# A change to a kernel

A Trainium2 kernel in Tile for eight cores. Each change is traced through the code before it is run; then its result is given, and at the end why.

## The inputs

From the reference program:

~~~python
D_MODEL = 2048
BATCH = 1
SEQ = 256
DEPTH = 1
CHUNK = 64
Q_BLOCK = 128
POOL_WINDOWS = (2, 4, 8, 16)
POOL_GROUPS = 4
POOL_WIDTH = D_MODEL // 2
POOL_GROUP_DIM = POOL_WIDTH // POOL_GROUPS
N_HEADS = 8
HEAD_DIM = D_MODEL // 32
V_DIM = 2 * HEAD_DIM
QK_WIDTH = N_HEADS * 2 * HEAD_DIM
ATTN_WIDTH = N_HEADS * V_DIM
N_BRANCHES = 2
IN_COLS = POOL_WIDTH + 2 * QK_WIDTH + ATTN_WIDTH + N_BRANCHES * D_MODEL
NUM_BUCKETS = 32
MAX_DISTANCE = 128
PEER_HEADS = 8
N_KEYS = 128
N_EXPERTS = N_KEYS * N_KEYS
PEER_KEY_DIM = 256
PEER_HALF = PEER_KEY_DIM // 2
PEER_TOPK = 16
PEER_TOKEN_BLOCK = 128
PLE_DIM = 256
ALPHA = (2 * DEPTH) ** 0.25
BETA = (8 * DEPTH) ** -0.25
LN_EPS = 1e-5
MASK_VALUE = -1e30
kernel_name = "hybrid_pool_diffattn_peer_deepnorm"
_drawn_inputs = setup_float32
def setup_float32(seed: int = 0) -> dict:
    key = jax.random.key(0)
    ks = jax.random.split(key, 32)
    f32 = jnp.float32
    nrm = lambda k, shape, s: jax.random.normal(k, shape, f32) * s
    L, D = DEPTH, D_MODEL
    return {
        "x": nrm(ks[0], (BATCH, SEQ, D), 1.0),
        "p": nrm(ks[1], (DEPTH, BATCH, SEQ, PLE_DIM), 1.0),
        "ln_in_g": 1.0 + nrm(ks[2], (D,), 0.02),
        "ln_in_b": nrm(ks[3], (D,), 0.02),
        "w_in": nrm(ks[4], (L, D, IN_COLS), D ** -0.5),
        "pool_grp_w": nrm(ks[5], (L, POOL_GROUPS, POOL_GROUP_DIM, POOL_GROUP_DIM), POOL_GROUP_DIM ** -0.5),
        "pool_scale": 1.0 + nrm(ks[6], (L, POOL_WIDTH), 0.1),
        "lambda_q1": nrm(ks[7], (L, HEAD_DIM), 0.1),
        "lambda_k1": nrm(ks[8], (L, HEAD_DIM), 0.1),
        "lambda_q2": nrm(ks[9], (L, HEAD_DIM), 0.1),
        "lambda_k2": nrm(ks[10], (L, HEAD_DIM), 0.1),
        "subln_g": 1.0 + nrm(ks[11], (L, V_DIM), 0.02),
        "w_branch_pool": nrm(ks[12], (L, POOL_WIDTH, D), POOL_WIDTH ** -0.5 * BETA),
        "w_branch_attn": nrm(ks[13], (L, ATTN_WIDTH, D), ATTN_WIDTH ** -0.5 * BETA),
        "gate_b": nrm(ks[14], (L, N_BRANCHES, D), 0.1),
        "w_out": nrm(ks[15], (L, D, D), D ** -0.5 * BETA),
        "ln1_g": 1.0 + nrm(ks[16], (L, D), 0.02),
        "ln1_b": nrm(ks[17], (L, D), 0.02),
        "peer_wq": nrm(ks[18], (L, D, PEER_HEADS * PEER_KEY_DIM), D ** -0.5),
        "peer_keys1": nrm(ks[19], (L, N_KEYS, PEER_HALF), PEER_HALF ** -0.5),
        "peer_keys2": nrm(ks[20], (L, N_KEYS, PEER_HALF), PEER_HALF ** -0.5),
        "peer_u": nrm(ks[21], (L, N_EXPERTS, D), D ** -0.5),
        "peer_v": nrm(ks[22], (L, N_EXPERTS, D), BETA),
        "ple_w": nrm(ks[23], (L, PLE_DIM, D), PLE_DIM ** -0.5 * BETA),
        "ple_gate_w": nrm(ks[24], (L, D, D), D ** -0.5),
        "ln2_g": 1.0 + nrm(ks[25], (L, D), 0.02),
        "ln2_b": nrm(ks[26], (L, D), 0.02),
        "rel_bias": nrm(ks[27], (NUM_BUCKETS, N_HEADS), 0.5),
    }
def setup_float32(seed=0):
    import zlib
    import numpy as np
    out = dict(_drawn_inputs(seed))
    spreads = {}
    factors = {'lambda_k1': 187.576,
     'lambda_q2': 5.488,
     'lambda_k2': 8.0,
     'subln_g': 4.167,
     'ln2_g': 20.352,
     'ln2_b': 21.593,
     'lambda_q1': 27.642}
    for name, (base, spread) in spreads.items():
        noise = np.random.default_rng([zlib.crc32(name.encode()), seed]).standard_normal(out[name].shape)
        drawn = base * np.exp(spread * noise) if base else spread * noise
        out[name] = __import__('jax').numpy.asarray(drawn.astype(out[name].dtype))
    for name, factor in factors.items():
        out[name] = (out[name] * factor).astype(out[name].dtype)
    return out
def setup_inputs():
    return {k: jnp.asarray(v).astype(jnp.bfloat16) for k, v in setup_float32(0).items()}
~~~

## The kernel

This version passes the check below.

~~~python
from collections import deque
import numpy as np
import concourse.bass as bass
from concourse import mybir
BF = mybir.dt.bfloat16
F32 = mybir.dt.float32
U32 = mybir.dt.uint32
OP = mybir.AluOpType
ACT = mybir.ActivationFunctionType
AX = mybir.AxisListType
ALPHA = 2.0 ** 0.25
DEPTH = 3
YP = ((0, 6), (6, 12), (12, 16))
FP = ((0, 6), (6, 10), (10, 14), (14, 16))
EPS = 1e-5
ALL8 = ("core_a", "core_b", "hbm")
BUCKET_STARTS = [0, 1, 2, 3, 4, 5, 6, 7, 8, 12, 16, 23, 32, 46, 64, 91]
WINDOWS = (2, 4, 8, 16)
def input_shard_spec():
    return {
        "w_branch_pool": (None, None, ALL8),
        "w_branch_attn": (None, None, ALL8),
        "gate_b": (None, None, ALL8),
        "w_out": (None, ALL8, None),
        "peer_wq": (None, None, ALL8),
        "peer_u": (None, ALL8, None),
        "peer_v": (None, ALL8, None),
        "ple_w": (None, None, ALL8),
        "ple_gate_w": (None, None, ALL8),
        "rel_bias": (None, ALL8),
    }
def _constants():
    import ml_dtypes
    bf = ml_dtypes.bfloat16
    ident = np.eye(128, dtype=np.float32)
    flip = ident[:, ::-1]
    iota = np.tile(np.arange(128, dtype=np.float32)[None, :], (128, 1))
    misc = np.concatenate([ident, flip, iota], axis=1).astype(bf)
    rel = np.arange(512) - 255
    n = np.abs(rel)
    bucket = np.searchsorted(np.array(BUCKET_STARTS), n, side="right") - 1 + 16 * (rel > 0)
    onehot = (np.arange(32)[:, None] == bucket[None, :]).astype(bf)
    t = np.arange(256)
    pool = np.zeros((8, 256, 256), np.float32)
    for c in range(8):
        w = WINDOWS[c // 2]
        cnt = np.minimum(t + 1, w).astype(np.float32)
        inside = (t[:, None] <= t[None, :]) & (t[:, None] > t[None, :] - w)
        pool[c] = inside / cnt[None, :] - np.eye(256)
    return misc, onehot, pool.astype(bf)
def kernel(tc, ins, outs):
    nc = tc.nc
    misc_np, onehot_np, pool_np = _constants()
    misc_d = nc.inline_tensor(misc_np, name="c_misc")
    onehot_d = nc.inline_tensor(onehot_np, name="c_onehot")
    pool_d = nc.inline_tensor(pool_np, name="c_pool")
    pid = nc.sync.partition_id()
    K = 1024
    with (
        tc.sbuf_pool(name="big", bufs=1) as big,
        tc.sbuf_pool(name="small", bufs=1) as small,
        tc.psum_pool(name="pacc", bufs=4) as pacc,
        tc.psum_pool(name="ptr", bufs=2) as ptr,
        tc.psum_pool(name="psm", bufs=2) as psm,
        tc.tile_pool(name="dram", bufs=1, space=bass.MemoryType.DRAM) as dram,
        tc.manual_schedule(),
    ):
        def at(kb, shape, dt, name):
            return big.tile(shape, dt, name=name, offset=int(kb * K))
        def acc():
            return pacc.tile([128, 512], F32, name="acc")
        def tr():
            return ptr.tile([128, 1024], BF, name="tr")
        def sm():
            return psm.tile([128, 512], F32, name="sm")
        queue = []
        def load(out, in_):
            d = nc.sync.dma_start(out=out, in_=in_)
            if len(queue) >= DEPTH:
                tc.add_manual_dep(
                    d.ins, queue[-DEPTH].ins.name,
                    mybir.DependencyInfo(mybir.DependencyClass.Sync, mybir.DependencyReason.DATA),
                    reason="bounded load queue",
                )
            queue.append(d)
        fillers = deque()
        def pump(ns):
            while fillers and ns > 0:
                cost, emit = fillers.popleft()
                emit()
                ns -= cost
        uT = at(0, [128, 16, 2048], BF, "uT")
        win = at(64, [128, 16, 1024], BF, "win")
        xt = at(96, [128, 2, 2048], BF, "xt")
        xh = at(104, [128, 2, 2048], BF, "xh")
        xnT = at(178, [128, 16, 256], BF, "xnT")
        mixg = at(128, [128, 8, 256], BF, "mixg")
        ypT = at(186, [128, 8, 256], BF, "ypT")
        yag = at(132, [128, 8, 256], BF, "yag")
        wbp = at(96, [128, 8, 256], BF, "wbp")
        wba = at(100, [128, 8, 256], BF, "wba")
        wout = at(104, [128, 2, 2048], BF, "wout")
        grpw = at(190, [128, 8, 256], BF, "grpw")
        ident = small.tile([128, 384], BF, name="ident")
        idt = ident[:, 0:128]
        flip = ident[:, 128:256]
        iota = ident[:, 256:384]
        Pm = at(120, [128, 2, 256], BF, "Pm")
        xs = ins["x"]
        for t in range(2):
            for hf in range(2):
                load(
                    xt[:, t, hf * 1024:(hf + 1) * 1024],
                    xs[0, t * 128:(t + 1) * 128, hf * 1024:(hf + 1) * 1024],
                )
        nc.scalar.dma_start(out=ident[:], in_=misc_d[:, :])
        rows_a = small.tile([32, 128], BF, name="rows_a")
        for i, nm in enumerate(("ln_in_g", "ln_in_b")):
            nc.scalar.dma_start(
                out=rows_a[16 * i:16 * i + 16, :], in_=ins[nm][:].flatten().rearrange("(c p) -> c p", p=128)
            )
        oh_b = at(199.25, [32, 512], BF, "oh_b")
        nc.scalar.dma_start(out=oh_b[:], in_=onehot_d[:, :])
        rb = small.tile([32, 1], BF, name="rb")
        nc.scalar.dma_start(out=rb[:], in_=ins["rel_bias"][:, :], allow_slow_non_contiguous=True)
        rows = at(198, [128, 128], BF, "rows")
        nc.gpsimd.memset(rows[:], 0.0)
        for i, nm in enumerate(("ln1_g", "ln1_b", "ln2_g", "ln2_b")):
            nc.scalar.dma_start(
                out=rows[32 + 16 * i:48 + 16 * i, :], in_=ins[nm][:].flatten().rearrange("(c p) -> c p", p=128)
            )
        nc.scalar.dma_start(
            out=rows[96:104, :], in_=ins["pool_scale"][0, :].flatten().rearrange("(c p) -> c p", p=128)
        )
        nc.scalar.dma_start(
            out=rows[104:108, :], in_=ins["gate_b"][0, :, :].rearrange("b (c p) -> (b c) p", p=128)
        )
        nc.scalar.dma_start(out=rows[108:109, :], in_=ins["subln_g"][0:1, :])
        lam_in = at(198.25, [128, 4, 64], BF, "lam_in")
        for i, nm in enumerate(("lambda_q1", "lambda_k1", "lambda_q2", "lambda_k2")):
            nc.scalar.dma_start(out=lam_in[:, i, :], in_=ins[nm][0, :].flatten().partition_broadcast(128))
        w3 = ins["w_in"][0, :, :].rearrange("(c p) n -> p c n", p=128)
        for c0 in range(0, 16, 8):
            for dst, src in ((256, 1024), (384, 2048), (128, 3072), (0, 0)):
                load(win[:, c0:c0 + 8, dst:dst + 128], w3[:, c0:c0 + 8, bass.ds(pid * 128 + src, 128)])
        pid_a = nc.scalar.partition_id()
        nc.scalar.dma_start(
            out=Pm[:], in_=pool_d[bass.ds(pid_a, 1), :, :].rearrange("o (t p) n -> p (o t) n", p=128)
        )
        nc.scalar.preload_act_table(ACT.Exp)
        eps_c = small.tile([128, 1], F32, name="eps_c")
        nc.gpsimd.memset(eps_c[:], EPS)
        mhalf = small.tile([128, 1], F32, name="mhalf")
        nc.gpsimd.memset(mhalf[:], -0.5)
        ones_f = small.tile([128, 128], F32, name="ones_f")
        nc.gpsimd.memset(ones_f[:], 1.0 / 2048.0)
        cols_ap = tr()
        nc.tensor.transpose(cols_ap[:, 0:32], rows_a[:], idt[0:32, 0:32])
        cols_a = small.tile([128, 32], F32, name="cols_a")
        nc.vector.tensor_copy(cols_a[:], cols_ap[:, 0:32])
        g_in, b_in = cols_a[:, 0:16], cols_a[:, 16:32]
        def rsqrt(out, in_, eps, n):
            nc.gpsimd.tensor_scalar(in_, in_, eps, None, OP.add)
            nc.gpsimd.tensor_tensor(out, in_, mhalf[0:n, :], OP.pow)
        st = [at(201.75 + t / 8, [128, 4, 6], F32, f"st{t}") for t in range(2)]
        mv = small.tile([128, 2, 2], F32, name="mv")
        rstd = small.tile([128, 2], F32, name="rstd")
        warm = sm()
        for j in range(10):
            nc.tensor.matmul(warm[:, :], xt[:, 0, 0:128], xt[:, 0, 0:512], start=True, stop=True)
        for t in range(2):
            for j in range(4):
                nc.vector.bn_stats(st[t][:, j, :], xt[:, t, j * 512:(j + 1) * 512])
            nc.vector.bn_aggr(mv[:, t, :], st[t][:])
            rsqrt(rstd[:, t:t + 1], mv[:, t, 1:2], EPS, 128)
        for t in range(2):
            nc.vector.tensor_scalar(
                xh[:, t, :], xt[:, t, :], mv[:, t, 0:1], rstd[:, t:t + 1], OP.subtract, OP.mult
            )
        for c2 in range(4):
            tp = tr()
            for c in range(4):
                for t in range(2):
                    nc.tensor.transpose(
                        tp[:, c * 256 + t * 128:c * 256 + t * 128 + 128],
                        xh[:, t, (c2 * 4 + c) * 128:(c2 * 4 + c + 1) * 128],
                        idt,
                    )
            for c in range(4):
                k = c2 * 4 + c
                if c % 2 == 0:
                    nc.vector.tensor_scalar(
                        xnT[:, k, :], tp[:, c * 256:(c + 1) * 256], g_in[:, k:k + 1], b_in[:, k:k + 1], OP.mult, OP.add
                    )
                else:
                    nc.scalar.activation(
                        xnT[:, k, :], tp[:, c * 256:(c + 1) * 256], ACT.Identity,
                        bias=b_in[:, k:k + 1], scale=g_in[:, k:k + 1],
                    )
        bv_p = sm()
        nc.tensor.matmul(bv_p[0:1, :], rb[:], oh_b[:], start=True, stop=True)
        bv = at(200.25, [1, 512], BF, "bv")
        nc.scalar.copy(bv[:], bv_p[0:1, :])
        bv_d = dram.tile([512], BF, name="bv_d")
        nc.scalar.dma_start(out=bv_d[:].unsqueeze(0), in_=bv[:])
        biasH = at(121, [128, 2, 256], BF, "biasH")
        for t in range(2):
            src = bv_d[:]
            hank = bass.AP(tensor=src.tensor, offset=src.offset + 128 - 128 * t, ap=[[1, 128], [1, 256 if t else 128]])
            nc.scalar.dma_start(out=biasH[:, t, 0:(256 if t else 128)], in_=hank)
        for dst, src in ((512, 4096), (768, 6144)):
            for c0 in range(0, 16, 8):
                load(win[:, c0:c0 + 8, dst:dst + 256], w3[:, c0:c0 + 8, bass.ds(pid * 256 + src, 256)])
        xo = at(186, [32, 2048], BF, "xo")
        load(xo[:], xs[0, bass.ds(pid * 32, 32), :])
        sto = small.tile([32, 4, 6], F32, name="sto")
        agb = small.tile([128, 32], F32, name="agb")
        u3 = ins["peer_u"][0].rearrange("(e p) d -> e p d", p=128)
        uraw = {}
        def load_u(e, kb):
            uraw[e] = at(kb, [128, 2048], BF, f"ur{e}")
            load(uraw[e][:], u3[e])
        halves = []
        def flip_u(e):
            for h in range(2):
                box = {}
                def one(k, h=h, box=box):
                    if k == 0:
                        box["tp"] = tr()
                    tp = box["tp"]
                    nc.tensor.transpose(
                        tp[:, k * 128:(k + 1) * 128], uraw[e][:, (h * 8 + k) * 128:(h * 8 + k + 1) * 128], idt
                    )
                    if k == 7:
                        dst = uT[:, h * 8:h * 8 + 8, e * 128:(e + 1) * 128]
                        src = tp[:].rearrange("p (k e) -> p k e", k=8)
                        if len(halves) % 5 in (0, 2, 4):
                            nc.vector.tensor_copy(dst, src)
                        else:
                            nc.scalar.copy(dst, src)
                        halves.append(e)
                for k in range(8):
                    fillers.append((66, lambda k=k, one=one: one(k)))
        load(grpw[:], ins["pool_grp_w"][0].rearrange("g (k p) n -> p (g k) n", p=128))
        load(wbp[:], ins["w_branch_pool"][0].rearrange("(c p) n -> p c n", p=128))
        load(wba[:], ins["w_branch_attn"][0].rearrange("(c p) n -> p c n", p=128))
        wo3 = ins["w_out"][0].rearrange("(c p) n -> p c n", p=128)
        wout_loaded = []
        gt = at(126, [128, 4, 256], BF, "gt")
        gates_done = []
        def gate(j):
            box = {}
            def one(k):
                if k == 0:
                    box["p"] = acc()
                g_p = box["p"]
                nc.tensor.matmul(
                    g_p[:, 0:256], win[:, k, 512 + j * 128:640 + j * 128], xnT[:, k, :], start=k == 0, stop=k == 15
                )
                if k == 15:
                    gates_done.append(j)
                    nc.scalar.activation(gt[:, j, :], g_p[:, 0:256], ACT.Tanh, bias=hgb[:, j:j + 1], scale=0.5)
            for k in range(16):
                fillers.append((131, lambda k=k: one(k)))
        env = {}
        def small_setup():
            cols_p = tr()
            nc.tensor.transpose(cols_p[:, 0:128], rows[:], idt)
            cols = small.tile([128, 128], F32, name="cols")
            nc.vector.tensor_copy(cols[:], cols_p[:, 0:128])
            g1, b1 = cols[:, 32:48], cols[:, 48:64]
            g2 = cols[:, 64:80]
            hgb = small.tile([128, 4], F32, name="hgb")
            nc.vector.tensor_scalar(hgb[:], cols[:, 104:108], 0.5, None, OP.mult)
            subg = small.tile([128, 1], F32, name="subg")
            nc.vector.tensor_scalar(subg[:], cols[:, 108:109], 0.8 * 128.0 ** 0.5, None, OP.mult)
            lprod = at(198.75, [128, 2, 64], F32, "lprod")
            for i in range(2):
                nc.vector.tensor_tensor(lprod[:, i, :], lam_in[:, 2 * i, :], lam_in[:, 2 * i + 1, :], OP.mult)
            lsum = small.tile([128, 2], F32, name="lsum")
            nc.vector.reduce_sum(lsum[:], lprod[:], AX.X)
            lexp = small.tile([128, 2], F32, name="lexp")
            nc.scalar.activation(lexp[:], lsum[:], ACT.Exp)
            nlam = small.tile([128, 1], F32, name="nlam")
            nc.vector.scalar_tensor_tensor(
                nlam[:], lexp[:, 1:2], -0.2, lexp[:, 0:1], OP.add, OP.subtract
            )
            nc.vector.memset(biasH[64:128, 0, 64:128], -1e30)
            nc.vector.memset(biasH[64:128, 1, 192:256], -1e30)
            env.update(cols=cols, g1=g1, b1=b1, g2=g2, hgb=hgb, subg=subg, nlam=nlam)
        a_xv = [acc() for _ in range(2)]
        a_qk = [acc() for _ in range(2)]
        for k in range(16):
            if k == 8:
                small_setup()
            for t in range(2):
                nc.tensor.matmul(
                    a_xv[t][:, 0:256], xnT[:, k, t * 128:(t + 1) * 128], win[:, k, 0:256],
                    start=k == 0, stop=k == 15,
                )
            for j in range(2):
                nc.tensor.matmul(
                    a_qk[j][:, 0:256], win[:, k, 256 + 128 * j:384 + 128 * j], xnT[:, k, :],
                    start=k == 0, stop=k == 15,
                )
        cols, g1, b1, g2, hgb, subg, nlam = (
            env[n] for n in ("cols", "g1", "b1", "g2", "hgb", "subg", "nlam")
        )
        xv = at(122, [128, 2, 256], BF, "xv")
        qkT = at(123, [128, 2, 256], BF, "qkT")
        nc.vector.tensor_scalar(qkT[:, 0, :], a_qk[0][:, 0:256], 0.125, None, OP.mult)
        nc.scalar.copy(qkT[:, 1, :], a_qk[1][:, 0:256])
        nc.vector.tensor_copy(xv[:, 0, :], a_xv[0][:, 0:256])
        nc.scalar.copy(xv[:, 1, :], a_xv[1][:, 0:256])
        yaT = at(124.5, [128, 256], BF, "yaT")
        ys = [at(194 + b / 2, [128, 8, e - b, 32], BF, f"ys{b}") for b, e in YP]
        yr = [at(136 + b / 2, [128, 8, e - b, 32], BF, f"yr{b}") for b, e in YP]
        x1g = [at(144 + 4 * i, [128, 8, 8, 32], BF, f"x1g{i}") for i in range(2)]
        x1s = at(123, [128, 16, 32], BF, "x1s")
        def x1(k):
            return x1g[k // 8][:, :, k % 8, :]
        sk = at(131, [16, 8, 96], BF, "sk")
        rk = at(177, [128, 96], BF, "rk")
        er = at(176, [128, 8, 64], BF, "er")
        Gs = at(186, [128, 8, 16, 32], BF, "Gs")
        Gr = at(152, [128, 8, 16, 32], BF, "Gr")
        fs = [at(186 + b / 2, [128, 8, e - b, 32], BF, f"fs{b}") for b, e in FP]
        fr = [at(160 + b / 2, [128, 8, e - b, 32], BF, f"fr{b}") for b, e in FP]
        zo = at(132, [128, 512], BF, "zo")
        og = [at(168 + 4 * i, [128, 8, 256], BF, f"og{i}") for i in range(2)]
        shared = [mixg, yag, *yr, *x1g, rk, er, Gr, *fr, *og]
        with tc.collective(
            replica_groups=[list(range(8))], shared_outs=[s[:] for s in shared], sems=len(shared)
        ) as cc:
            sems = iter(cc.sems)
            def send(out, in_, **kw):
                s = next(sems)
                inc = cc.remote_dma_broadcast_einops(out[:], in_, remote_sem=s, **kw)
                cc.wait_inc(s, inc, acquire=[out[:]])
            nmx = small.tile([128, 2, 2], F32, name="nmx")
            zs = small.tile([128, 2, 2], F32, name="zs")
            prs = [at(196 + 2 * t, [128, 2, 256], F32, f"pr{t}") for t in range(2)]
            aa = at(194, [128, 2, 256], BF, "aa")
            aT = at(125, [128, 2, 256], BF, "aT")
            load(wout[:], wo3)
            load_u(0, 112)
            load_u(1, 116)
            for j in range(4):
                gate(j)
            fillers.append((1, lambda: [load_u(e, 64 + 4 * (e - 4)) for e in range(4, 12)]))
            for e in range(2):
                flip_u(e)
            fillers.append((0, lambda: load_u(2, 112)))
            fillers.append((0, lambda: load_u(3, 116)))
            scs = []
            for t in range(2):
                km = 128 * (t + 1)
                sc = [acc(), acc()]
                scs.append(sc)
                for a in range(2):
                    nc.tensor.matmul(
                        sc[a][:, 0:km], flip, biasH[:, t, 0:km], start=True, stop=False
                    )
                    nc.tensor.matmul(
                        sc[a][:, 0:km], qkT[64 * a:64 * a + 64, 0, t * 128:(t + 1) * 128],
                        qkT[64 * a:64 * a + 64, 1, 0:km], start=False, stop=True,
                    )
            mix = at(124, [128, 256], BF, "mix")
            mx_p = sm()
            for t in range(2):
                nc.tensor.matmul(mx_p[:, 0:256], xv[:, t, 0:128], Pm[:, t, :], start=t == 0, stop=t == 1)
            nc.scalar.copy(mix[:], mx_p[:, 0:256])
            send(mixg, mix[:], repeat="R p f -> S p R f")
            aT_p = sm()[:].bitcast(BF)
            kms = (128, 256)
            for t in range(2):
                mx = small.tile([128, 2], F32, name=f"mx{t}")
                for a in range(2):
                    nc.vector.reduce_max(mx[:, a:a + 1], scs[t][a][:, 0:kms[t]], AX.X)
                nc.vector.tensor_scalar(nmx[:, t, :], mx[:], -1.0, None, OP.mult)
                for a in range(2):
                    nc.scalar.activation(
                        prs[t][:, a, 0:kms[t]], scs[t][a][:, 0:kms[t]], ACT.Exp, bias=nmx[:, t, a:a + 1],
                        accum_out=zs[:, t, a:a + 1],
                    )
            for t in range(2):
                km, pr = kms[t], prs[t]
                rz = small.tile([128, 2], F32, name=f"rz{t}")
                nc.vector.reciprocal(rz[:], zs[:, t, :])
                rl = small.tile([128, 1], F32, name=f"rl{t}")
                nc.vector.tensor_tensor(rl[:], rz[:, 1:2], nlam[:], OP.mult)
                nc.vector.tensor_scalar(pr[:, 1, 0:km], pr[:, 1, 0:km], rl[:], None, OP.mult)
                nc.vector.scalar_tensor_tensor(
                    aa[:, t, 0:km], pr[:, 0, 0:km], rz[:, 0:1], pr[:, 1, 0:km], OP.mult, OP.add
                )
                pump(2100 if t == 0 else 500)
                for kt in range(t + 1):
                    nc.tensor.transpose(
                        aT_p[:, kt * 256 + t * 128:kt * 256 + t * 128 + 128], aa[:, t, kt * 128:(kt + 1) * 128], idt
                    )
                nc.vector.tensor_copy(
                    aT[:, 0:t + 1, t * 128:(t + 1) * 128],
                    aT_p[:, 0:512].rearrange("p (k q) -> p k q", k=2)[:, 0:t + 1, t * 128:(t + 1) * 128],
                )
            yT_p = sm()[:].bitcast(BF)
            yns = []
            for t in range(2):
                if t == 1:
                    pump(400)
                o_p = acc()
                for kt in range(t + 1):
                    nc.tensor.matmul(
                        o_p[:, 0:128], aT[:, kt, t * 128:(t + 1) * 128], xv[:, kt, 128:256],
                        start=kt == 0, stop=kt == t,
                    )
                sq = at(195.5, [128, 128], F32, "sq")
                ms = small.tile([128, 1], F32, name=f"ms{t}")
                nc.scalar.activation(sq[:], o_p[:, 0:128], ACT.Square, accum_out=ms[:])
                ra = small.tile([128, 1], F32, name=f"ra{t}")
                rsqrt(ra[:], ms[:], 128.0 * EPS, 128)
                yn = at(195 + t * 0.25, [128, 128], BF, f"yn{t}")
                yns.append((yn, o_p, ra))
            for t in range(2):
                yn, o_p, ra = yns[t]
                nc.vector.tensor_scalar(yn[:], o_p[:, 0:128], ra[:], None, OP.mult)
            pump(1300)
            for t in range(2):
                nc.tensor.transpose(yT_p[:, t * 128:(t + 1) * 128], yns[t][0][:], idt)
            nc.vector.tensor_scalar(yaT[:], yT_p[:, 0:256], subg[:], None, OP.mult)
            send(yag, yaT[:], repeat="R p f -> S p R f")
            for j in range(4):
                nc.vector.bn_stats(sto[:, j, :], xo[:, j * 512:(j + 1) * 512])
            nc.vector.tensor_scalar(agb[:], cols_a[:], ALPHA, None, OP.mult)
            so = small.tile([32, 4], F32, name="so")
            nc.vector.bn_aggr(so[:, 0:2], sto[:])
            rsqrt(so[:, 1:2], so[:, 1:2], EPS, 32)
            dgo = at(201, [32, 2, 32], F32, "dgo")
            for i in range(2):
                nc.vector.tensor_scalar(dgo[:, i, :], ident[0:32, 0:32], so[:, i:i + 1], 2048.0, OP.mult, OP.mult)
            xo_p = tr()
            for k in range(16):
                nc.tensor.transpose(xo_p[:, k * 32:(k + 1) * 32], xo[:, k * 128:(k + 1) * 128], ident[0:32, 0:32])
            while len(gates_done) < 4:
                pump(1)
            pump(1)
            for j2 in range(4):
                yp_p = acc()
                for o in range(2):
                    j = 2 * j2 + o
                    for kk in range(2):
                        nc.tensor.matmul(
                            yp_p[:, o * 256:(o + 1) * 256], grpw[:, 2 * j2 + kk, o * 128:(o + 1) * 128],
                            mixg[:, 2 * j2 + kk, :], start=kk == 0, stop=kk == 1,
                        )
                for o in range(2):
                    j = 2 * j2 + o
                    if o:
                        nc.scalar.activation(
                            ypT[:, j, :], yp_p[:, o * 256:(o + 1) * 256], ACT.Copy, scale=cols[:, 96 + j:97 + j]
                        )
                    else:
                        nc.vector.tensor_scalar(
                            ypT[:, j, :], yp_p[:, o * 256:(o + 1) * 256], cols[:, 96 + j:97 + j], None, OP.mult
                        )
            nc.scalar.preload_act_table(ACT.Sqrt)
            for e in range(2, 12):
                flip_u(e)
            m0 = at(120, [128, 2, 256], F32, "m0")
            m1 = at(196, [128, 2, 256], F32, "m1")
            mb = at(122, [128, 2, 256], BF, "mb")
            bp_p = acc()
            for o in range(2):
                for k in range(8):
                    nc.tensor.matmul(
                        bp_p[:, o * 256:(o + 1) * 256], wbp[:, k, o * 128:(o + 1) * 128], ypT[:, k, :],
                        start=k == 0, stop=k == 7,
                    )
            for o in range(2):
                nc.vector.scalar_tensor_tensor(
                    m0[:, o, :], gt[:, o, :], 1.0, bp_p[:, o * 256:(o + 1) * 256], OP.add, OP.mult
                )
            xno = at(202, [128, 16, 32], F32, "xno")
            bc_p = sm()
            nc.tensor.matmul(
                bc_p[:, 0:64], ones_f[0:32, :], dgo[:].rearrange("p a b -> p (a b)"), start=True, stop=True
            )
            bco = at(201.25, [128, 2, 32], F32, "bco")
            nc.vector.tensor_copy(bco[:].rearrange("p a b -> p (a b)"), bc_p[:, 0:64])
            def b16(ap):
                return ap.unsqueeze(1).to_broadcast([128, 16, 32])
            def c32(ap):
                return ap.unsqueeze(2).to_broadcast([128, 16, 32])
            nc.vector.tensor_tensor(
                xno[:], xo_p[:, 0:512].rearrange("p (k t) -> p k t", k=16), b16(bco[:, 0, :]), OP.subtract
            )
            nc.vector.tensor_tensor(xno[:], xno[:], b16(bco[:, 1, :]), OP.mult)
            nc.vector.tensor_tensor(xno[:], xno[:], c32(agb[:, 0:16]), OP.mult)
            nc.vector.tensor_tensor(xno[:], xno[:], c32(agb[:, 16:32]), OP.add)
            pump(300)
            ba_ps = [acc(), acc()]
            for o in range(2):
                ba_p = ba_ps[o]
                for k in range(8):
                    nc.tensor.matmul(
                        ba_p[:, 0:256], wba[:, k, o * 128:(o + 1) * 128], yag[:, k, :],
                        start=k == 0, stop=k == 7,
                    )
                nc.vector.scalar_tensor_tensor(
                    m1[:, o, :], gt[:, 2 + o, :], 1.0, ba_p[:, 0:256], OP.add, OP.mult
                )
                nc.vector.tensor_tensor(mb[:, o, :], m0[:, o, :], m1[:, o, :], OP.add)
            pump(1000)
            x1own = at(96, [128, 16, 32], F32, "x1own")
            pstA = at(124, [128, 16, 2, 32], F32, "pst")
            for p4, (b, e) in enumerate(YP):
                for h2 in range((e - b) // 2):
                    y_p = acc()
                    for o in range(2):
                        k = b + h2 * 2 + o
                        for kk in range(2):
                            nc.tensor.matmul(
                                y_p[:, o * 256:(o + 1) * 256], wout[:, kk, k * 128:(k + 1) * 128], mb[:, kk, :],
                                start=kk == 0, stop=kk == 1,
                            )
                    dst = ys[p4][:, :, 2 * h2:2 * h2 + 2, :].rearrange("p s k t -> p k s t")
                    src = y_p[:].rearrange("p (k s t) -> p k s t", k=2, s=8)
                    if h2 % 2 == 0:
                        nc.scalar.activation(dst, src, ACT.Copy, scale=0.5)
                    else:
                        nc.vector.tensor_scalar(dst, src, 0.5, None, OP.mult)
                send(yr[p4], ys[p4][:], rearrange="R p S k t -> S p R k t")
            def norm(nm, recv, pieces, res, pst, kb, gaps):
                t_p = sm()
                done = []
                for piece, (b, e), gap in zip(recv, pieces, gaps):
                    n = e - b
                    pump(gap)
                    s_p = sm()
                    for r in range(8):
                        nc.tensor.matmul(
                            s_p[:, 0:32 * n], idt, piece[:, r, :, :].rearrange("p k t -> p (k t)"),
                            start=r == 0, stop=r == 7,
                        )
                    nc.vector.tensor_tensor(
                        pst[:, b:e, 0, :], s_p[:, 0:32 * n].rearrange("p (k t) -> p k t", k=n), res[:, b:e, :], OP.add
                    )
                    nc.scalar.activation(pst[:, b:e, 1, :], pst[:, b:e, 0, :], ACT.Square)
                    if e == 16:
                        pump(500)
                    done.extend(range(b, e))
                    for k in done if e == 16 else ():
                        nc.tensor.matmul(
                            t_p[:, 0:64], ones_f[:], pst[:, k, :, :].rearrange("p a t -> p (a t)"),
                            start=k == 0, stop=k == 15,
                        )
                mur = at(kb, [128, 2, 32], F32, f"mur{nm}")
                nc.vector.tensor_copy(mur[:, 0, :], t_p[:, 0:32])
                m2 = at(kb + 0.25, [128, 32], F32, f"m2{nm}")
                nc.vector.tensor_tensor(m2[:], mur[:, 0, :], mur[:, 0, :], OP.mult)
                nc.vector.scalar_tensor_tensor(m2[:], t_p[:, 32:64], EPS, m2[:], OP.add, OP.subtract)
                nc.scalar.activation(m2[:], m2[:], ACT.Sqrt)
                nc.vector.reciprocal(mur[:, 1, :], m2[:])
                return mur
            def bk(ap, n=8):
                return ap.unsqueeze(1).to_broadcast([128, n, 32])
            mur = norm("a", yr, YP, xno, pstA, 195.5, (1500, 500, 1500))
            xc = at(120, [128, 16, 32], F32, "xc")
            for i in range(2):
                h = slice(8 * i, 8 * i + 8)
                nc.vector.tensor_tensor(xc[:, h, :], pstA[:, h, 0, :], bk(mur[:, 0, :]), OP.subtract)
                nc.vector.tensor_tensor(xc[:, h, :], xc[:, h, :], bk(mur[:, 1, :]), OP.mult)
                nc.vector.tensor_tensor(
                    xc[:, h, :], xc[:, h, :], g1[:, h].unsqueeze(2).to_broadcast([128, 8, 32]), OP.mult
                )
                nc.vector.tensor_tensor(
                    x1s[:, h, :], xc[:, h, :], b1[:, h].unsqueeze(2).to_broadcast([128, 8, 32]), OP.add
                )
                send(x1g[i], x1s[:, h, :], repeat="R p k t -> S p R k t")
            nc.vector.tensor_tensor(x1own[:], xc[:], b1.unsqueeze(2).to_broadcast([128, 16, 32]), OP.add)
            base = at(141, [128, 16, 32], F32, "base")
            nc.vector.tensor_scalar(base[:], x1own[:], ALPHA, None, OP.mult)
            nc.scalar.preload_act_table(ACT.Exp)
            wq = at(186, [128, 16, 256], BF, "wq")
            load(wq[:], ins["peer_wq"][0].rearrange("(c p) n -> p c n", p=128))
            load_u(12, 112)
            load_u(13, 116)
            for e in (12, 13):
                flip_u(e)
            plg = at(178, [128, 16, 256], BF, "plg")
            load(plg[:], ins["ple_gate_w"][0].rearrange("(c p) n -> p c n", p=128))
            plw = at(202, [128, 2, 256], BF, "plw")
            load(plw[:], ins["ple_w"][0].rearrange("(c p) n -> p c n", p=128))
            pn = at(123, [128, 2, 256], BF, "pn")
            load(pn[:], ins["p"][0, 0].rearrange("(t p) n -> p t n", p=128))
            kn = at(124, [128, 2, 128], BF, "kn")
            load(kn[:, 0, :], ins["peer_keys1"][0])
            load(kn[:, 1, :], ins["peer_keys2"][0])
            kT = at(177.25, [128, 2, 128], BF, "kT")
            pT = at(203, [128, 2, 256], BF, "pT")
            pump(7000)
            load_u(14, 64)
            load_u(15, 68)
            for e in (14, 15):
                flip_u(e)
            tp = tr()
            for i in range(2):
                nc.tensor.transpose(tp[:, i * 128:(i + 1) * 128], kn[:, i, :], idt)
                for t in range(2):
                    nc.tensor.transpose(
                        tp[:, 256 + i * 256 + t * 128:384 + i * 256 + t * 128], pn[:, t, i * 128:(i + 1) * 128], idt
                    )
            nc.vector.tensor_copy(kT[:].rearrange("p a b -> p (a b)"), tp[:, 0:256])
            nc.vector.tensor_copy(pT[:].rearrange("p a b -> p (a b)"), tp[:, 256:768])
            hg = at(194, [128, 16, 256], BF, "hg")
            hbox = {}
            def expert(e):
                while halves.count(e) < 2:
                    pump(1)
                if e % 2 == 0:
                    hbox["p"] = acc()
                h_p = hbox["p"]
                o = e % 2
                for k in range(16):
                    nc.tensor.matmul(
                        h_p[:, o * 256:(o + 1) * 256], uT[:, k, e * 128:(e + 1) * 128], x1(k),
                        start=k == 0, stop=k == 15,
                    )
                if o:
                    nc.scalar.activation(
                        hg[:, e - 1:e + 1, :].rearrange("p a b -> p (a b)"), h_p[:], ACT.Gelu
                    )
            vv = [None] * 16
            v3 = ins["peer_v"][0].rearrange("(e p) d -> e p d", p=128)
            def load_v(*order):
                for e in order:
                    ve_ = at(64 + 4 * e, [128, 2048], BF, f"v{e}")
                    load(ve_[:], v3[e])
                    vv[e] = ve_
            qT = at(143, [128, 2, 256], BF, "qT")
            qL = at(135, [128, 2, 256], BF, "qL")
            for i in range(2):
                q_p = acc()
                for k in range(16):
                    nc.tensor.matmul(
                        q_p[:, 0:256], wq[:, k, i * 128:(i + 1) * 128], x1(k),
                        start=k == 0, stop=k == 15,
                    )
                nc.scalar.copy(qT[:, i, :], q_p[:, 0:256])
                nc.vector.tensor_tensor(qL[:, i, :], q_p[:, 0:256], qT[:, i, :], OP.subtract)
            load_v(8, 9, 2, 3, 4, 5, 6, 7, 12, 13, 14, 15)
            expert(0)
            pks = []
            for t in range(2):
                s_p = sm()
                for i in range(2):
                    for qq in (qT, qL):
                        nc.tensor.matmul(
                            s_p[:, i * 128:(i + 1) * 128], qq[:, i, t * 128:(t + 1) * 128], kT[:, i, :],
                            start=qq is qT, stop=qq is qL,
                        )
                s = at(128 + 4 * t, [128, 2, 128], F32, f"s_sb{t}")
                nc.scalar.copy(s[:].rearrange("p a b -> p (a b)"), s_p[:, 0:256])
                v16 = at(133 + (0 + 832 * t) / K, [128, 2, 16], F32, f"v16{t}")
                i16 = at(133 + (128 + 832 * t) / K, [128, 2, 16], U32, f"i16{t}")
                for i in range(2):
                    nc.vector.max(v16[:, i, 0:8], s[:, i, :])
                    nc.vector.max_index(i16[:, i, 0:8], v16[:, i, 0:8], s[:, i, :])
                    nc.vector.match_replace(s[:, i, :], v16[:, i, 0:8], s[:, i, :], -3e38)
                    nc.vector.max(v16[:, i, 8:16], s[:, i, :])
                    nc.vector.max_index(i16[:, i, 8:16], v16[:, i, 8:16], s[:, i, :])
                cand = at(129, [128, 16, 16], F32, "cand")
                nc.vector.tensor_tensor(
                    cand[:], v16[:, 0, :].unsqueeze(2).to_broadcast([128, 16, 16]),
                    v16[:, 1, :].unsqueeze(1).to_broadcast([128, 16, 16]), OP.add,
                )
                cf = cand[:].rearrange("p a b -> p (a b)")
                cv = at(133 + (256 + 832 * t) / K, [128, 16], F32, f"cv{t}")
                ci = at(133 + (320 + 832 * t) / K, [128, 16], U32, f"ci{t}")
                nc.vector.max(cv[:, 0:8], cf)
                nc.vector.max_index(ci[:, 0:8], cv[:, 0:8], cf)
                nc.vector.match_replace(cf, cv[:, 0:8], cf, -3e38)
                nc.vector.max(cv[:, 8:16], cf)
                nc.vector.max_index(ci[:, 8:16], cv[:, 8:16], cf)
                ncm = small.tile([128, 1], F32, name=f"ncm{t}")
                nc.vector.tensor_scalar(ncm[:], cv[:, 0:1], -1.0, None, OP.mult)
                ex = at(133 + (384 + 832 * t) / K, [128, 16], F32, f"ex{t}")
                z = small.tile([128, 1], F32, name=f"z{t}")
                nc.scalar.activation(ex[:], cv[:], ACT.Exp, bias=ncm[:], accum_out=z[:])
                rzz = small.tile([128, 1], F32, name=f"rzz{t}")
                nc.vector.reciprocal(rzz[:], z[:])
                pk = at(133 + (448 + 832 * t) / K, [128, 3, 16], BF, f"pk{t}")
                nc.vector.tensor_scalar(pk[:, 2, :], ex[:], rzz[:], None, OP.mult)
                ab = at(133 + (576 + 832 * t) / K, [128, 2, 16], U32, f"ab{t}")
                nc.vector.tensor_scalar(ab[:, 0, :], ci[:], 4, None, OP.logical_shift_right)
                nc.vector.tensor_scalar(ab[:, 1, :], ci[:], 15, None, OP.bitwise_and)
                abf = at(133 + (704 + 832 * t) / K, [128, 2, 16], BF, f"abf{t}")
                nc.vector.tensor_copy(abf[:], ab[:])
                i16f = at(133 + (768 + 832 * t) / K, [128, 2, 16], BF, f"i16f{t}")
                nc.vector.tensor_copy(i16f[:], i16[:])
                for i in range(2):
                    eq = at(130, [128, 16, 16], BF, "eq")
                    nc.vector.tensor_tensor(
                        eq[:], abf[:, i, :].unsqueeze(2).to_broadcast([128, 16, 16]),
                        iota[:, 0:16].unsqueeze(1).to_broadcast([128, 16, 16]), OP.is_equal,
                    )
                    nc.vector.tensor_tensor(
                        eq[:], eq[:], i16f[:, i, :].unsqueeze(1).to_broadcast([128, 16, 16]), OP.mult
                    )
                    with nc.allow_low_precision("exact small integers"):
                        nc.vector.reduce_sum(pk[:, i, :], eq[:], AX.X)
                pks.append(pk)
            for e in range(1, 5):
                expert(e)
            while fillers:
                pump(1)
            tpk = tr()
            for t in range(2):
                for i in range(3):
                    nc.tensor.transpose(
                        tpk[0:16, i * 256 + t * 128:i * 256 + t * 128 + 128], pks[t][:, i, :], idt
                    )
            for i in range(3):
                nc.vector.tensor_copy(
                    sk[:, :, i * 32:(i + 1) * 32],
                    tpk[0:16, i * 256:(i + 1) * 256].rearrange("p (s t) -> p s t", s=8),
                )
            send(rk, sk[:], rearrange="R j S f -> S (R j) f")
            oh1 = at(128, [128, 32, 128], BF, "oh1")
            oh2 = at(104, [128, 32, 128], BF, "oh2")
            rkf = at(143, [128, 96], F32, "rkf")
            nc.vector.tensor_copy(rkf[:], rk[:])
            for t in range(32):
                nc.vector.tensor_scalar(
                    oh1[:, t, :], iota, rkf[:, t:t + 1], rkf[:, 64 + t:65 + t], OP.is_equal, OP.mult
                )
                nc.vector.tensor_scalar(oh2[:, t, :], iota, rkf[:, 32 + t:33 + t], None, OP.is_equal)
            load_v(0, 1)
            for e in range(5, 10):
                expert(e)
            for t4 in range(8):
                if t4 % 2:
                    expert(10 + t4 // 2)
                gp = sm()
                for j in range(4):
                    t = t4 * 4 + j
                    nc.tensor.matmul(
                        gp[:, j * 128:(j + 1) * 128], oh2[:, t, :], oh1[:, t, :], start=True, stop=True
                    )
                dst = Gs[:].rearrange("p s i t -> p (s i) t")[:, :, t4 * 4:t4 * 4 + 4]
                src = gp[:].rearrange("p (t e) -> p e t", t=4)
                if t4 % 2 == 0:
                    nc.scalar.copy(dst, src)
                else:
                    nc.vector.tensor_copy(dst, src)
            send(Gr, Gs[:], rearrange="R p S i t -> S p R i t")
            load_v(10, 11)
            for e in range(14, 16):
                expert(e)
            es = at(135, [128, 8, 64], BF, "es")
            for i in range(2):
                e_p = acc()
                for k in range(16):
                    nc.tensor.matmul(
                        e_p[:, 0:256], plg[:, k, i * 128:(i + 1) * 128], x1(k),
                        start=k == 0, stop=k == 15,
                    )
                for kk in range(2):
                    nc.tensor.matmul(
                        e_p[:, 256:512], plw[:, kk, i * 128:(i + 1) * 128], pT[:, kk, :],
                        start=kk == 0, stop=kk == 1,
                    )
                th = at(143, [128, 256], F32, "th")
                nc.scalar.activation(th[:], e_p[:, 0:256], ACT.Tanh, scale=0.5)
                nc.vector.tensor_scalar(th[:], th[:], 0.5, 0.5, OP.mult, OP.add)
                nc.vector.tensor_tensor(
                    es[:, :, i * 32:(i + 1) * 32], th[:].rearrange("p (s t) -> p s t", s=8),
                    e_p[:, 256:512].rearrange("p (s t) -> p s t", s=8), OP.mult,
                )
            send(er, es[:], rearrange="R p S f -> S p R f")
            basef = base[:].rearrange("p k t -> p (k t)")
            nc.vector.tensor_tensor(basef, basef, er[:].rearrange("p r f -> p (r f)"), OP.add)
            dg = at(136, [128, 16, 128], BF, "dg")
            for k in range(16):
                nc.vector.tensor_scalar(dg[:, k, :], idt, g2[:, k:k + 1], None, OP.mult)
            bq = at(140, [128, 512], BF, "bq")
            for q in range(4):
                nc.sync.dma_start(
                    out=bq[32 * q:32 * q + 32, :], in_=ins["ln2_b"][:].flatten()[q * 512:(q + 1) * 512].partition_broadcast(32)
                )
            for e in range(16):
                hv = hg[:, e, :].rearrange("p (r t) -> p r t", r=8)
                nc.vector.tensor_tensor(hv, hv, Gr[:, :, e, :], OP.mult)
            for p4, (b, e_) in enumerate(FP):
                for h2 in range((e_ - b) // 2):
                    f_p = acc()
                    for o in range(2):
                        k = b + h2 * 2 + o
                        for e in range(16):
                            nc.tensor.matmul(
                                f_p[:, o * 256:(o + 1) * 256], vv[e][:, k * 128:(k + 1) * 128], hg[:, e, :],
                                start=e == 0, stop=e == 15,
                            )
                    dst = fs[p4][:, :, 2 * h2:2 * h2 + 2, :].rearrange("p s k t -> p k s t")
                    src = f_p[:].rearrange("p (k s t) -> p k s t", k=2, s=8)
                    if p4 == 3:
                        nc.scalar.copy(dst[:, 0:1], src[:, 0:1])
                        nc.vector.tensor_copy(dst[:, 1:2], src[:, 1:2])
                    elif h2 % 2 == 0:
                        nc.scalar.copy(dst, src)
                    else:
                        nc.vector.tensor_copy(dst, src)
                send(fr[p4], fs[p4][:], rearrange="R p S k t -> S p R k t")
            nc.scalar.preload_act_table(ACT.Sqrt)
            pstB = at(128, [128, 16, 2, 32], F32, "pstB")
            mur = norm("b", fr, FP, base, pstB, 143.5, (0, 0, 0, 0))
            zf = at(133, [128, 4, 4, 32], BF, "zf")
            zt = at(134, [128, 4, 4, 32], F32, "zt")
            pz = pstB[:, :, 0, :].rearrange("p (q m) t -> p q m t", q=4)
            for h in range(2):
                hm = slice(2 * h, 2 * h + 2)
                for x, (o, i0, op, j) in enumerate(((zt, pz, OP.subtract, 0), (zf, zt, OP.mult, 1))):
                    nc.vector.tensor_tensor(
                        o[:, :, hm, :], i0[:, :, hm, :] if x else pz[:, :, hm, :],
                        mur[:, j, :].unsqueeze(1).unsqueeze(1).to_broadcast([128, 4, 2, 32]), op,
                    )
                o_p = acc()
                for q in range(4):
                    for m in range(2):
                        nc.tensor.matmul(
                            o_p[32 * q:32 * q + 32, m * 128:(m + 1) * 128], zf[:, q, 2 * h + m, :],
                            dg[:, 4 * q + 2 * h + m, :], start=True, stop=True, tile_position=(0, 32 * q),
                        )
                hc = slice(256 * h, 256 * h + 256)
                nc.vector.tensor_tensor(zo[:, hc], o_p[:, 0:256], bq[:, hc], OP.add)
                send(og[h], zo[:, hc], repeat="R p f -> S p R f")
                for q in range(4):
                    (nc.sync if q % 2 else nc.scalar).dma_start(
                        out=outs[0][0, :, q * 512 + 256 * h:q * 512 + 256 * h + 256].rearrange("(r t) f -> t r f", r=8),
                        in_=og[h][32 * q:32 * q + 32, :, :],
                    )
~~~

## The check

Each version is built for the chip and then run in the instruction-level simulator with its race detector on. The run must end, and the outputs must be finite and agree with the reference within bounds. A version can fail by a data race, a semaphore race, a deadlock, NaN or inf, wrong values, a read of memory that it has not written, or a refusal by the build. The simulator fills memory that was never written with NaN and refuses most reads of bytes that still belong to an earlier tile. Tile gives a tile its slot at its first write; tiles of one tag take their slots in the order in which the code first writes them, while other ready work may be reordered; a deadlock over slots is found when the kernel is built. The race detector takes semaphore waits and drains, with what follows from them, as order. Queue order serves between TensorE's matmuls and transposes, except in the row-tile case below; on another engine it does not order a compute instruction's write after an earlier compute instruction's read, whatever the distance. It also counts as data races, when nothing orders them, two engines on one PSUM bank and 32-partition quadrant, reads included; two matmuls from different row tiles of one tiling mode into one bank and quadrant; and two Pool instructions in which different Q7 cores both read or both write the same 16 partitions, the cores being counted from each operand's start partition. A wait on an engine's compute instruction covers its earlier compute instructions. Most reads of SBUF or PSUM bytes last written under another tensor's name are refused, padding included.

## Change 1, to the kernel above

~~~diff
--- before.py
+++ after.py
@@ -10,6 +10,8 @@
 AX = mybir.AxisListType
 ALPHA = 2.0 ** 0.25
 DEPTH = 3
+EO = (0, 1, 4, 5, 6, 7, 8, 9, 10, 11, 2, 3, 12, 13, 14, 15)
+USLOT = {0: 112, 1: 116, 2: 112, 3: 116, 12: 64, 13: 68, 14: 72, 15: 76, **{e: 48 + 4 * e for e in range(4, 12)}}
 YP = ((0, 6), (6, 12), (12, 16))
 FP = ((0, 6), (6, 10), (10, 14), (14, 16))
 EPS = 1e-5
@@ -217,8 +219,8 @@
         agb = small.tile([128, 32], F32, name="agb")
         u3 = ins["peer_u"][0].rearrange("(e p) d -> e p d", p=128)
         uraw = {}
-        def load_u(e, kb):
-            uraw[e] = at(kb, [128, 2048], BF, f"ur{e}")
+        def load_u(e):
+            uraw[e] = at(USLOT[e], [128, 2048], BF, f"ur{e}")
             load(uraw[e][:], u3[e])
         halves = []
         def flip_u(e):
@@ -343,15 +345,16 @@
             aa = at(194, [128, 2, 256], BF, "aa")
             aT = at(125, [128, 2, 256], BF, "aT")
             load(wout[:], wo3)
-            load_u(0, 112)
-            load_u(1, 116)
+            load_u(0)
+            load_u(1)
             for j in range(4):
                 gate(j)
-            fillers.append((1, lambda: [load_u(e, 64 + 4 * (e - 4)) for e in range(4, 12)]))
-            for e in range(2):
+            fillers.append((1, lambda: [load_u(e) for e in range(4, 12)]))
+            after = {1: (2, 3), 4: (12,), 5: (13,), 6: (14,), 7: (15,)}
+            for e in EO:
                 flip_u(e)
-            fillers.append((0, lambda: load_u(2, 112)))
-            fillers.append((0, lambda: load_u(3, 116)))
+                if e in after:
+                    fillers.append((0, lambda e=e: [load_u(i) for i in after[e]]))
             scs = []
             for t in range(2):
                 km = 128 * (t + 1)
@@ -463,8 +466,6 @@
                             ypT[:, j, :], yp_p[:, o * 256:(o + 1) * 256], cols[:, 96 + j:97 + j], None, OP.mult
                         )
             nc.scalar.preload_act_table(ACT.Sqrt)
-            for e in range(2, 12):
-                flip_u(e)
             m0 = at(120, [128, 2, 256], F32, "m0")
             m1 = at(196, [128, 2, 256], F32, "m1")
             mb = at(122, [128, 2, 256], BF, "mb")
@@ -496,6 +497,8 @@
             nc.vector.tensor_tensor(xno[:], xno[:], b16(bco[:, 1, :]), OP.mult)
             nc.vector.tensor_tensor(xno[:], xno[:], c32(agb[:, 0:16]), OP.mult)
             nc.vector.tensor_tensor(xno[:], xno[:], c32(agb[:, 16:32]), OP.add)
+            wq = at(186, [128, 16, 256], BF, "wq")
+            load(wq[:], ins["peer_wq"][0].rearrange("(c p) n -> p c n", p=128))
             pump(300)
             ba_ps = [acc(), acc()]
             for o in range(2):
@@ -580,12 +583,6 @@
             base = at(141, [128, 16, 32], F32, "base")
             nc.vector.tensor_scalar(base[:], x1own[:], ALPHA, None, OP.mult)
             nc.scalar.preload_act_table(ACT.Exp)
-            wq = at(186, [128, 16, 256], BF, "wq")
-            load(wq[:], ins["peer_wq"][0].rearrange("(c p) n -> p c n", p=128))
-            load_u(12, 112)
-            load_u(13, 116)
-            for e in (12, 13):
-                flip_u(e)
             plg = at(178, [128, 16, 256], BF, "plg")
             load(plg[:], ins["ple_gate_w"][0].rearrange("(c p) n -> p c n", p=128))
             plw = at(202, [128, 2, 256], BF, "plw")
@@ -598,10 +595,6 @@
             kT = at(177.25, [128, 2, 128], BF, "kT")
             pT = at(203, [128, 2, 256], BF, "pT")
             pump(7000)
-            load_u(14, 64)
-            load_u(15, 68)
-            for e in (14, 15):
-                flip_u(e)
             tp = tr()
             for i in range(2):
                 nc.tensor.transpose(tp[:, i * 128:(i + 1) * 128], kn[:, i, :], idt)
@@ -613,7 +606,8 @@
             nc.vector.tensor_copy(pT[:].rearrange("p a b -> p (a b)"), tp[:, 256:768])
             hg = at(194, [128, 16, 256], BF, "hg")
             hbox = {}
-            def expert(e):
+            def expert(i):
+                e = EO[i]
                 while halves.count(e) < 2:
                     pump(1)
                 if e % 2 == 0:
@@ -633,6 +627,9 @@
             v3 = ins["peer_v"][0].rearrange("(e p) d -> e p d", p=128)
             def load_v(*order):
                 for e in order:
+                    for u, kb in USLOT.items():
+                        while kb == 64 + 4 * e and halves.count(u) < 2:
+                            pump(1)
                     ve_ = at(64 + 4 * e, [128, 2048], BF, f"v{e}")
                     load(ve_[:], v3[e])
                     vv[e] = ve_
@@ -647,7 +644,7 @@
                     )
                 nc.scalar.copy(qT[:, i, :], q_p[:, 0:256])
                 nc.vector.tensor_tensor(qL[:, i, :], q_p[:, 0:256], qT[:, i, :], OP.subtract)
-            load_v(8, 9, 2, 3, 4, 5, 6, 7, 12, 13, 14, 15)
+            load_v(8, 9, 4, 5, 6, 7, 12, 13, 14, 15)
             expert(0)
             pks = []
             for t in range(2):
@@ -734,7 +731,7 @@
                     oh1[:, t, :], iota, rkf[:, t:t + 1], rkf[:, 64 + t:65 + t], OP.is_equal, OP.mult
                 )
                 nc.vector.tensor_scalar(oh2[:, t, :], iota, rkf[:, 32 + t:33 + t], None, OP.is_equal)
-            load_v(0, 1)
+            load_v(0, 1, 2, 3)
             for e in range(5, 10):
                 expert(e)
             for t4 in range(8):
~~~

### Trace

1. The diff by hunk.
 - New constants `EO` (expert order) and `USLOT` (KiB offset of each raw-u tile).
 - `load_u(e)` takes its offset from `USLOT`.
 - The flips of all 16 experts go into `fillers` in `EO` order, with load fillers after 1, 4, 5, 6, 7. The old later flips and loads are removed.
 - `wq` (186..194) is declared and loaded earlier, after `xno` and before `pump(300)`.
 - `expert(i)` maps through `EO`. `load_v` pumps until the raw-u tile at the same offset is flipped. v2 and v3 load later.

2. Offsets. e=4..11 give 48+16=64 up to 92, the old values. 12..15 sit at 64, 68, 72, 76, over ur4..ur7. ur0/ur2 share 112 and ur1/ur3 share 116. win is 64..96, xt 96..112, xh 104..120, wout 104..112. All stay within earlier-used space.

3. Is each uraw written before its flip emits? Filler order: four gates, load 4..11, flip 0, flip 1, load 2,3, flip 4, load 12, flip 5, load 13, flip 6, load 14, flip 7, load 15, flips 8..11, 2, 3, 12..15. `fillers` is a FIFO, so every flip's `one(k)` reads `uraw[e]` after its load filler. The lambda `e=e` binds early, and `after` is a local dict. ur0 and ur1 load directly beforehand. That closes.

4. Slot reuse: load 12 at 64 comes after flip 4 has emitted all 16 transposes, so ur4's readers precede it in the program; Tile adds the wait for the release. ur2 follows flip 1, hence flip 0 too. 13, 14, 15 likewise follow 5, 6, 7. Does ur4 at 64 still overwrite win? The load filler stands after all gate fillers, and the a_xv/a_qk reads of win are earlier. Closed.

5. Does a second tile at an occupied offset upset later readers? Tiles over 112..120 next: oh2 at 104 with [128,32,128] BF is 8 KiB per partition, 104..112. v12..v15 occupy 112, 116, 120, 124. `load_v(...,12,13,14,15)` writes v12 at 112, over ur0/ur2, and v13 at 116, over ur1/ur3. With e=12, kb==112 matches u=0 and u=2: pump until `halves.count(2)==2`. With e=13, u=1 and u=3. v14 at 120 and v15 at 124 match no raw slot; they lie over xc, x1s, pn and kn, as before.

6. `load_v` for 8 and 9 targets 96 and 100: no u slot. These overlie x1own (96..98), wbp and wba. v4 at 80 matches u=8, v5 84 u=9, v6 88 u=10, v7 92 u=11. In `EO`, 8..11 precede 2 and 3, so pumping for v4..v7 empties through flip 11, and v12, v13 through flips 2 and 3. `load_v(0, 1, 2, 3)`: kb 64, 68, 72, 76 match u=4/12, 5/13, 6/14, 7/15. `while fillers: pump(1)` after experts has already emptied the queue. v10 and v11 at 104, 108 come after Gs use of oh2, as before.

7. Could a pump loop spin for ever? `pump` returns if the queue is empty, and `halves.count(u) < 2` would then loop in Python. All 16 flips are in the queue, and `USLOT` keys are 0..15 only. `halves` appends at k==7 for each h, twice per e. It ends.

8. The `tr()` tag has 2 slots. A flip half allocates at k==0, writes immediately, and holds until its copy at k==7. If `pump` stops mid-half, other `tr()` users interleave: xo_p, `tp` for kn/pn, tpk. xo_p is allocated before `while len(gates_done) < 4: pump(1)`. Its reader, the xno subtraction, comes later. Are flips pumped between? `pump(1)` after that loop runs one filler: if the gates have just completed, the load filler. In the passing code the same ordering held. Earlier pumps total 2100+500+400+1300=4300 ns, gates cost 4*16*131=8384, so gates remain at xo_p; the while loop finishes gates exactly and `pump(1)` issues the loads. No half is open at xo_p, and the next pump is `pump(300)`, after xo_p's last read.

9. Now `tp = tr()` for kn/pn following `pump(7000)`: a half may be open. One open half holds a slot; tp takes the other slot. With two slots, tp's first write waits on the previous half's copy, which is already issued. The open half's remaining transposes follow tp's on the tensor queue, and tp's own copies do not depend on them. No cycle. The next half at k==0 needs the slot of the open half or tp, both with issued readers by then. The old code also allowed a mid-half stop here.

10. Interleaving in `load_v`: pump stops when count reaches 2, at a half boundary. `expert` pumps likewise. The `acc` pool: are any accs held across those pumps? `expert(e)` with even e allocates `hbox["p"]` after its pump; odd e pumps while h_p is open, but flips use tr and gates are done. Does `EO` keep pairs adjacent? 0,1 | 4,5 | 6,7 | 8,9 | 10,11 | 2,3 | 12,13 | 14,15: yes. Each even opens and the following odd closes, writing `hg[:, e-1:e+1]`. The calls expert(0); expert(1..4); 5..9; 10+t4//2 = 10,11,12,13; 14,15 cover all 16 indices. expert(0) then expert(1) leaves the pair open across the topk, which allocates only sm, as before.

11. Early `wq` at 186..194. Which tiles held those bytes and are read or written later? ypT at 186, [128,8,256] BF = 4 KiB, 186..190: read by bp_p matmuls, before. grpw 190..194: read in the yp_p loop, before. xo at 186 [32,2048] is 4 KiB: is it read after? The xo transposes to xo_p are before, bn_stats before. ypT overlies xo in the passing code. Next, ys at 194: ys0 194..197, ys1 197..200, ys2 200..202; wq ends at 194. aa at 194 is unaffected. m1 at 196..198 clear. xnT is 178..186, [128,16,256] = 8 KiB; gates read it, no overlap. Gs and fs at 186 come after qT's reads of wq; Gs is 8*16*32*2 = 8 KiB, 186..194, written at t4 after the q matmuls. plg at 178..186 stays.

12. The wq tile's pieces: is any write in 186..194 between the new and old place? m0 120, mb 122, x1own 96, pstA 124 (16*2*32*4=4 KiB, 124..128), mur 195.5, xc 120..122, x1s 123. None. x1own at 96 overlies wbp; unchanged.

13. Now raw-u lifetimes against those temporaries: ur2 at 112..116 and ur3 at 116..120 persist longer, until flips 2 and 3 near `load_v`. Who else writes 112..120? Previously ur12/ur13 did. xh (104..120) and Pm (120) are older; wout is 104..112. m0 and xc start at 120. oh2 104..112. None intrude. 64..80 with ur12..15 live until `while fillers`: v0..v3 are all loaded after rk. v2/v3 at 72, 76 were moved for that reason.

14. The remaining load hazard is DEPTH. `load` adds a dependency on the load three earlier, all on sync. A load_u inside a filler now waits on tile release: load 12 waits for flip 4's transposes, which are issued before it. wq's load on the sync queue waits for ypT readers and grpw readers, issued already. Could sync block on something issued later on tensor? Program order is kept under `manual_schedule`, and each wait is on earlier instructions, so no cycle. Does a receive depend on a sync-queue load? wq waits on bp_p, needing mixg from peers; every core's mix send precedes it and uses earlier loads only. Closed.

15. The uT writes: uT at 0..64, [128,16,2048] BF = 64 KiB; regions per e disjoint. Copies alternate by `len(halves) % 5`, index only. Each half is read by one engine, from a `tr()` tile of its own, [128,1024] BF = 2 KiB, one bank.

16. Pump timing changes in `norm`: pumps now draw different fillers, longer queue. In norm s_p and t_p hold both sm slots: t_p is first written only at e==16, after s_p. Flips use only tr, so sm is untouched. The ACT table: flip copies on scalar are Copy, present in every set by the Trainium skill's ScalarE page. Load fillers in `norm` pumps may issue sync DMAs, harmless to sends.

17. vv ordering: f_p reads `vv[e]` for all e, 0..15: loaded 8,9,4..7,12..15; 0..3; 10,11. Complete. hg at 194..202 written by Gelu after ys; plw 202, pT 203 after xno (202..204) unchanged.

18. The riskiest new access is load_v's write over raw-u slots while flips remain queued; the `while kb == 64 + 4 * e and halves.count(u) < 2` line closes it, with `while fillers` before v0..v3. The early wq write is closed by bp_p and the yp_p loop standing before it. No fault is found, so a pass is forecast.

Verdict before the run: it passes the check (chance of passing: 87 in 100).

### Result

The version passed the check.

## Why change 1 passed

A near version deadlocked:

~~~text
concourse.bass_interp.DeadlockException: Deadlock detected!
Tile ur13_931 (needed by I-932, InstDMACopy from kernel.py::79) is waiting for a slot of tag 'offset=118784 bytes=4096 bufs=1 align_bytes=32' of pool 'big' (bufs=1); all of that tag's slots are held by ur3_788.
If the tiles on a line above must be live at the same time, raise bufs= for their tag or give some of them another tag.
If tiles on the same bytes must be live at the same time, give one of them other bytes, for example with offset= or a larger ring window.
Core 0, ins I-934, InstDMACopy from kernel.py::79 deadlocked waiting for instruction I-932, InstDMACopy from kernel.py::79 to start in instruction I-934
[cut]
~~~

From that version to this one (the hunks that bear on the fault; 6 others are left out):

~~~diff
--- before.py
+++ after.py
@@ -12,4 +12,5 @@
 DEPTH = 3
 EO = (0, 1, 4, 5, 6, 7, 8, 9, 10, 11, 2, 3, 12, 13, 14, 15)
+USLOT = {0: 112, 1: 116, 2: 112, 3: 116, 12: 64, 13: 68, 14: 72, 15: 76, **{e: 48 + 4 * e for e in range(4, 12)}}
 YP = ((0, 6), (6, 12), (12, 16))
 FP = ((0, 6), (6, 10), (10, 14), (14, 16))
@@ -345,13 +346,14 @@
             aT = at(125, [128, 2, 256], BF, "aT")
             load(wout[:], wo3)
-            load_u(0, 112)
-            load_u(1, 116)
+            load_u(0)
+            load_u(1)
             for j in range(4):
                 gate(j)
-            fillers.append((1, lambda: [load_u(e, 64 + 4 * (e - 4)) for e in range(4, 12)]))
-            for e in range(2):
+            fillers.append((1, lambda: [load_u(e) for e in range(4, 12)]))
+            after = {1: (2, 3), 4: (12,), 5: (13,), 6: (14,), 7: (15,)}
+            for e in EO:
                 flip_u(e)
-            fillers.append((0, lambda: load_u(2, 112)))
-            fillers.append((0, lambda: load_u(3, 116)))
+                if e in after:
+                    fillers.append((0, lambda e=e: [load_u(i) for i in after[e]]))
             scs = []
             for t in range(2):
@@ -582,10 +584,4 @@
             nc.vector.tensor_scalar(base[:], x1own[:], ALPHA, None, OP.mult)
             nc.scalar.preload_act_table(ACT.Exp)
-            wq = at(186, [128, 16, 256], BF, "wq")
-            load(wq[:], ins["peer_wq"][0].rearrange("(c p) n -> p c n", p=128))
-            load_u(12, 112)
-            load_u(13, 116)
-            for e in (12, 13):
-                flip_u(e)
             plg = at(178, [128, 16, 256], BF, "plg")
             load(plg[:], ins["ple_gate_w"][0].rearrange("(c p) n -> p c n", p=128))
@@ -636,4 +628,7 @@
             def load_v(*order):
                 for e in order:
+                    for u, kb in USLOT.items():
+                        while kb == 64 + 4 * e and halves.count(u) < 2:
+                            pump(1)
                     ve_ = at(64 + 4 * e, [128, 2048], BF, f"v{e}")
                     load(ve_[:], v3[e])
~~~

The place most likely to break is a raw-u slot reloaded before its last flip is issued. The near version does `load_u(13, 116)` after `norm("a", ...)`, while its order `EO` puts 2 and 3 behind 4..11.

Counting its fillers from `pump(300)`, the pumps of 300, 1000, 1500, 500, 1500 and 500 emit 5+16+23+8+23+8 = 83 transposes, and `pump(7000)` emits 107, in all 190. Flips 0, 1, 4..11, 2 and 3 need 12×16 = 192.

So two transposes of ur3 stand behind the `kn` transposes on the tensor queue. Those need the `kn` load, which stands on the sync queue behind ur13's load, which waits for ur3's slot: a cycle. ur2 is finished at 176, which fits a message that names ur13 and ur3 at offset 118784 (116 KiB). The middle of the cycle is inferred; the message is cut.

The rule, from the message and code: a write to an occupied slot must not stand ahead, through the queues, of that slot's last reader. `after = {...}` appends each reload behind the flip that frees its slot, 12..15 now at 64..76. v13, which still takes 116, is held until flip 3 is issued by `halves.count(u) < 2`.

On a chip. No chip run of this version is shown, and a pass in the simulator leaves that open.

The trace in hindsight. Steps 2 and 13 give wrong extents: `xt` and `xh` are [128, 2, 2048] in BF, 8 KiB each, so they take 96..104 and 104..112, not 96..112 and 104..120. The verdict does not turn on this. Steps 4 and 14 decide it: each reload follows the 16 transposes that free its slot, and each load waits only on earlier instructions. Steps 5 and 6 close v12 and v13. Step 9 tests only the `tr()` slots at the `kn` transposes and does not count the 190 of 192 transposes issued there, which is the margin the near version missed. The pass settles, for the simulator, the early `wq` write of step 11 and the moved v2 and v3. Removing the `halves.count` loop alone was not run.

To carry over. When a queue of deferred work is reordered, count what the pumps have issued at each reload of a fixed-offset tile, and check that the slot's last reader is already issued, or stands behind nothing that waits on that load's queue.
